# A change to a kernel

A Trainium2 kernel in Tile for eight cores. Each change is traced through the code before it is run; then its result is given, and at the end why.

## The inputs

From the reference program:

~~~python
D_MODEL = 1024
BATCH = 1
SEQ = 512
DEPTH = 1
GRID_W = 64
CTX_LEN = 256
SSD_HEAD_DIM = 64
SSD_INNER = D_MODEL
SSD_HEADS = SSD_INNER // SSD_HEAD_DIM
SSD_GROUPS = 4
SSD_STATE = 128
SSD_CHUNK = 128
D_CONV = 5
SSD_NORM_EPS = 1e-5
XBC_W = SSD_INNER + 2 * SSD_GROUPS * SSD_STATE
POOL_W = D_MODEL // 2
POOL_WINDOWS = (2, 4, 8, 16)
POOL_GROUPS = len(POOL_WINDOWS)
POOL_GW = POOL_W // POOL_GROUPS
GMLP_W = D_MODEL // 2
GMLP_GROUPS = 4
GMLP_GW = GMLP_W // GMLP_GROUPS
GMLP_CHUNK = 128
LN_EPS = 1e-5
N_BRANCH = 3
MOE_GROUPS = 4
EXPERTS_PER_GROUP = 4
N_EXPERTS = MOE_GROUPS * EXPERTS_PER_GROUP
MOE_TOP_K = 2
D_EXPERT = D_MODEL // 2
RMS_EPS = 1e-6
OFF_Z = 0
OFF_XBC = OFF_Z + SSD_INNER
OFF_DT = OFF_XBC + XBC_W
OFF_POOL = OFF_DT + 2 * SSD_HEADS
OFF_GMLP = OFF_POOL + POOL_W
OFF_GATE = OFF_GMLP + 2 * GMLP_W
PROJ_W = OFF_GATE + N_BRANCH * D_MODEL
kernel_name = 'hybrid_ssd_pool_gmlp_hmoe_dit'
F32 = jnp.float32
~~~

The reference program's inputs, by name, type and shape, before any split over the cores:

~~~text
x: bfloat16 [1, 512, 1024]
c: bfloat16 [1, 1024]
ctx: bfloat16 [1, 256, 1024]
c_ctx: bfloat16 [1024]
w_mod: bfloat16 [1, 1024, 6144]
b_mod: bfloat16 [1, 6144]
g_norm1: bfloat16 [1, 1024]
g_norm2: bfloat16 [1, 1024]
w_in: bfloat16 [1, 1024, 7712]
conv_w: bfloat16 [1, 5, 2048]
conv_b: bfloat16 [1, 2048]
dt_bias: bfloat16 [1, 2, 16]
a_log: bfloat16 [1, 2, 16]
d_skip: bfloat16 [1, 16]
ssd_norm_g: bfloat16 [1, 1024]
pool_w: bfloat16 [1, 4, 128, 128]
pool_scale: bfloat16 [1, 512]
gmlp_ln_g: bfloat16 [1, 512]
gmlp_ln_b: bfloat16 [1, 512]
gmlp_ws: bfloat16 [1, 4, 128, 128]
gmlp_bs: bfloat16 [1, 4, 128]
w_br_ssd: bfloat16 [1, 1024, 1024]
w_br_pool: bfloat16 [1, 512, 1024]
w_br_gmlp: bfloat16 [1, 512, 1024]
w_o: bfloat16 [1, 1024, 1024]
w_rg: bfloat16 [1, 1024, 4]
b_rg: bfloat16 [1, 4]
w_re: bfloat16 [1, 1024, 16]
b_re: bfloat16 [1, 16]
w_e_in: bfloat16 [1, 16, 1024, 1024]
w_e_out: bfloat16 [1, 16, 512, 1024]
g_final: bfloat16 [1024]
~~~

## The kernel

This version passes the check below. Parts that the changes do not touch are left out, as marked.

~~~python
import numpy as np
import ml_dtypes
from concourse import mybir
import concourse.bass as bass
ACT = mybir.ActivationFunctionType
ALU = mybir.AluOpType
AX = mybir.AxisListType
bf = mybir.dt.bfloat16
f32 = mybir.dt.float32
hf = mybir.dt.float16
i32 = mybir.dt.int32
u32 = mybir.dt.uint32
ALL = [list(range(8))]
DBG = None
OFF_Z, OFF_XBC = 0, 1024
OFF_DT = 3072
OFF_POOL = 3104
OFF_GMLP = 3616
OFF_GATE = 4640
CAP = 128
NEG_W = {0: 2, 1: 4, 2: 8, 3: 16}
def input_shard_spec():
    c8 = ("core_a", "core_b", "hbm")
    g4 = ("core_a", "core_b")
    return {
        "w_mod": (None, c8, None), "c": (None, c8), "c_ctx": (c8,),
        "w_e_in": (None, c8, None, None), "w_e_out": (None, c8, None, None),
        "gmlp_ws": (None, g4, None, None), "gmlp_bs": (None, g4, None), "pool_w": (None, g4, None, None),
        "pool_scale": (None, c8), "gmlp_ln_g": (None, c8), "gmlp_ln_b": (None, c8),
        "d_skip": (None, c8), "a_log": (None, None, c8), "dt_bias": (None, None, c8),
    }
def _box(n, w):
    pos = np.arange(n)
    lo = np.clip(pos - w // 2, 0, n)
    hi = np.clip(pos + (w - w // 2), 0, n)
    m = np.zeros((n, n))
    for i in range(n):
        m[i, lo[i]:hi[i]] = 1.0 / (hi[i] - lo[i])
    return m
def _pool_table():
    out = []
    for w in (2, 4, 8, 16):
        full = np.kron(_box(8, w), _box(64, w)) - np.eye(512)
        out.append(full.T)
    return np.stack(out).astype(np.float16)
def _consts():
    k = np.arange(128)
    tri_u = (k[:, None] <= k[None, :])
    tri_l = (k[:, None] >= k[None, :])
    tri_s = (k[:, None] < k[None, :])
    iota = np.broadcast_to(k[None, :], (128, 128))
    return np.concatenate([np.eye(128), tri_u, tri_l, tri_s, np.ones((128, 128)), iota], axis=1).astype(ml_dtypes.bfloat16)
def kernel(tc, ins, outs):
    nc = tc.nc
    V, S, G, T, SY = nc.vector, nc.scalar, nc.gpsimd, nc.tensor, nc.sync
    out = outs[0]
    cdram = nc.inline_tensor(_consts(), name="consts_tab")
    pdram = nc.inline_tensor(_pool_table(), name="pool_tab")
    with tc.sbuf_pool(name="sb", bufs=1) as sb, tc.tile_pool(name="wk", bufs=7) as wk, \
            tc.psum_pool(name="ps", bufs=8) as pp:
        def dump(name, ap, shape, dt=f32):
            if DBG is None:
                return
            d = nc.dram_tensor("dbg_" + name, list(shape), dt)
            DBG[name] = 1
            SY.dma_start(out=d[tuple(slice(None) for _ in shape)], in_=ap)
        tags = {"xt": "A", "wei0": "A", "wbs": "C", "hn": "C", "oall": "C", "wm2": "D", "prr": "D",
                "diag": "E", "xsl1": "E", "wm1": "G", "ysb1": "G", "cbm0": "H0", "h2": "H0", "cbm1": "H1", "x2": "H1",
                "wxs": "W0", "xoT": "W0", "wB": "W1", "x1s": "W1", "wC": "W2", "x1": "W2", "wz": "W3", "m2": "W3",
                "wpl": "W4", "m3": "W4", "rt": "W5", "m1": "W5", "xo": "W6", "h2n": "W6", "rab": "W7", "on": "W7",
                "ptab": "K", "selT1": "K", "xdt": "M", "sel1": "M",
                "xw": "N", "selw1": "N", "hs": "O", "x2g": "O", "tgr": "P", "sz": "P",
                "em0": "e0", "mg": "e0", "em1": "e1", "x1q": "e1", "em2": "e2", "h2b": "e2", "em3": "e3", "x2q": "e3",
                "ce0": "c0", "of": "c0", "ce1": "c1", "ysq": "c1", "ce2": "c2", "yg": "c2",
                "wbpg": "Z", "wei1": "Z", "wg": "Y", "weo0": "Y", "hT": "X", "weo1": "X", "wo": "O2", "part": "O2"}
        def st(shape, dt=bf, name=None):
            return sb.tile(list(shape), dt, name=name, tag=tags.get(name, name))
        def psf(shape=(128, 512), dt=f32):
            return pp.tile(list(shape), dt, name="ps", tag="ps")
        def copy_v(o, i):
            return V.tensor_copy(o, i)
        def copy_s(o, i):
            return S.activation(o, i, ACT.Copy)
        def gather_all(dst, src, n=1, pairs=None, stream=None, **pat):
            pairs = pairs or [(dst, src)]
            with tc.collective(replica_groups=ALL, shared_outs=[dst], sems=1, stream=stream) as cc:
                (recv,) = cc.sems
                tot = 0
                for o, i in pairs:
                    tot += cc.remote_dma_broadcast_einops(o, i, remote_sem=recv, **pat)
                cc.wait_inc(recv, tot, acquire=[dst])
        def rsqrt(o, x, name, shape):
            u = st(shape, f32, name="nu_" + name)
            ui = u[:].bitcast(i32)
            V.tensor_scalar(ui, x.bitcast(i32), 1, None, ALU.logical_shift_right)
            V.tensor_scalar(o.bitcast(i32), ui, -1.0, float(0x5F1FFFF9), ALU.mult, ALU.add)
            for a, b in ((0.703952253, 0.703952253 * 2.38924456), (0.5, 1.5)):
                V.tensor_tensor(u[:], o, o, ALU.mult)
                V.scalar_tensor_tensor(u[:], u[:], -a, x, ALU.mult, ALU.mult)
                V.scalar_tensor_tensor(o, u[:], b, o, ALU.add, ALU.mult)
        pid = SY.partition_id()
        vpid = V.partition_id()
        cst = st([128, 768], name="cst")
        stg = st([128, 128], name="stg")
        crow = wk.tile([1, 2, 128], bf, name="crow", tag="b")
        wm1 = st([128, 2048], name="wm1")
        xt = st([128, 6, 1024], name="xt")
        G.memset(stg[:], 0.0)
        S.dma_start(out=crow[:, 0, :], in_=ins["c"][0:1, :])
        S.dma_start(out=crow[:, 1, :], in_=ins["c_ctx"][:].rearrange("(o p) -> o p", o=1))
        SY.dma_start(out=wm1[:, 0:1024], in_=ins["w_mod"][0, :, 0:1024])
        SY.dma_start(out=wm1[:, 1024:2048], in_=ins["w_mod"][0, :, 1024:2048])
        S.dma_start(out=cst[:], in_=cdram[:, :])
        for j in range(2):
            SY.dma_start(out=xt[:, 2 * j:2 * j + 2, :], in_=ins["x"][0, 256 * j:256 * j + 256, :].rearrange("(j p) n -> p j n", p=128))
        SY.dma_start(out=xt[:, 4:6, :], in_=ins["ctx"][0].rearrange("(j p) n -> p j n", p=128))
        ident, m_u, m_l, m_s, ones_b, iota = (cst[:, 128 * i:128 * i + 128] for i in range(6))
        cb_off = (128 * pid, 1024 + 128 * (pid // 2), 1536 + 128 * (pid // 2))
        S.dma_start(out=stg[16:24, :], in_=ins["g_norm1"][0].rearrange("(k p) -> k p", p=128))
        S.dma_start(out=stg[48:96, :], in_=ins["b_mod"][0].rearrange("(k p) -> k p", p=128))
        for q in range(3):
            SY.dma_start(out=stg[5 * q:5 * q + 5, :], in_=ins["conv_w"][0, :, bass.ds(cb_off[q], 128)])
        S.dma_start(out=stg[15:16, 0:64], in_=ins["pool_scale"][0:1, :])
        S.dma_start(out=stg[24:32, :], in_=ins["g_norm2"][0].rearrange("(k p) -> k p", p=128))
        S.dma_start(out=stg[32:40, :], in_=ins["ssd_norm_g"][0].rearrange("(k p) -> k p", p=128))
        S.dma_start(out=stg[40:48, :], in_=ins["g_final"][:].rearrange("(k p) -> k p", p=128))
        def wslice(name, off, n):
            t = st([128, 8, n], name=name)
            SY.dma_start(out=t[:], in_=ins["w_in"][0, :, bass.ds(off, n)].rearrange("(k p) n -> p k n", p=128))
            return t
        wdt = st([128, 8, 32], name="wdt")
        SY.dma_start(out=wdt[:], in_=ins["w_in"][0, :, OFF_DT:OFF_DT + 32].rearrange("(k p) n -> p k n", p=128))
        dtb = st([128, 4], name="dtb")
        SY.dma_start(out=dtb[:], in_=ins["dt_bias"][0].rearrange("d h -> (d h)").unsqueeze(0).broadcast_to([128, 4]))
        alg = st([128, 4], name="alg")
        SY.dma_start(out=alg[:], in_=ins["a_log"][0].rearrange("d h -> (d h)").unsqueeze(0).broadcast_to([128, 4]))
        dsk = st([128, 2], name="dsk")
        SY.dma_start(out=dsk[:], in_=ins["d_skip"][0:1, :].broadcast_to([128, 2]))
        wxs = wslice("wxs", OFF_XBC + cb_off[0], 128)
        wB = wslice("wB", OFF_XBC + cb_off[1], 128)
        wC = wslice("wC", OFF_XBC + cb_off[2], 128)
        cbrow = st([1, 3, 128], name="cbrow")
        for q in range(3):
            SY.dma_start(out=cbrow[:, q, :], in_=ins["conv_b"][0:1, bass.ds(cb_off[q], 128)])
        wv = wslice("wv", OFF_GMLP + 512 + 64 * pid, 64)
        wz = wslice("wz", OFF_Z + 128 * pid, 128)
        wu = wslice("wu", OFF_GMLP + 64 * pid, 64)
        wpl = wslice("wpl", OFF_POOL + 128 * (pid // 2), 128)
        wst = st([128, 128], name="wst")
        SY.dma_start(out=wst[:], in_=ins["gmlp_ws"][0, 0])
        gbs = st([1, 128], name="gbs")
        SY.dma_start(out=gbs[:], in_=ins["gmlp_bs"][0, 0:1, :])
        lng = st([128, 64], name="lng")
        SY.dma_start(out=lng[:], in_=ins["gmlp_ln_g"][0:1, :].broadcast_to([128, 64]))
        lnb = st([128, 64], name="lnb")
        SY.dma_start(out=lnb[:], in_=ins["gmlp_ln_b"][0:1, :].broadcast_to([128, 64]))
        ptab = st([128, 4, 512], hf, name="ptab")
        SY.dma_start(out=ptab[:], in_=pdram[bass.ds(pid // 2, 1), :, :].rearrange("o (k p) n -> p (o k) n", p=128))
        pw = st([128, 64], name="pw")
        SY.dma_start(out=pw[:], in_=ins["pool_w"][0, 0, :, bass.ds(64 * (pid % 2), 64)])
        wg = wslice("wg", OFF_GATE + 384 * pid, 384)
        xo = st([64, 1024], name="xo")
        SY.dma_start(out=xo[:], in_=ins["x"][0, bass.ds(64 * pid, 64), :])
        wm2 = st([128, 4096], name="wm2")
        for h in range(8):
            SY.dma_start(out=wm2[:, 512 * h:512 * h + 512], in_=ins["w_mod"][0, :, 2048 + 512 * h:2560 + 512 * h])
        def bulk(dst, src, ks, p=128, base=0):
            for k in range(ks):
                for h in range(2):
                    SY.dma_start(out=dst[base:base + p, k, 512 * h:512 * h + 512], in_=src[p * k:p * k + p, 512 * h:512 * h + 512])
        wbpg = st([128, 8, 1024], name="wbpg")
        for k in range(0, 8, 2):
            for base, nm in ((0, "w_br_pool"), (64, "w_br_gmlp")):
                SY.dma_start(out=wbpg[base:base + 64, k:k + 2, :], in_=ins[nm][0, 64 * k:64 * k + 128, :].rearrange("(r p) n -> p r n", p=64))
        wbs = st([128, 8, 1024], name="wbs")
        bulk(wbs, ins["w_br_ssd"][0], 8)
        wo = st([128, 8, 1024], name="wo")
        bulk(wo, ins["w_o"][0], 8)
        wrb = st([128, 8, 20], name="wrb")
        SY.dma_start(out=wrb[:, :, 0:4], in_=ins["w_rg"][0].rearrange("(k p) n -> p k n", p=128))
        SY.dma_start(out=wrb[:, :, 4:20], in_=ins["w_re"][0].rearrange("(k p) n -> p k n", p=128))
        brow = st([1, 20], name="brow")
        SY.dma_start(out=brow[:, 0:4], in_=ins["b_rg"][0:1, :])
        SY.dma_start(out=brow[:, 4:20], in_=ins["b_re"][0:1, :])
        wei, weo = [], []
        def load_expert(e):
            wei.append(st([128, 8, 1024], name="wei%d" % e))
            weo.append(st([128, 4, 1024], name="weo%d" % e))
            bulk(wei[e], ins["w_e_in"][0, e], 8)
            bulk(weo[e], ins["w_e_out"][0, e], 4)
        identh = st([128, 128], hf, name="identh")
        G.tensor_copy(identh[:], ident)
        identh = identh[:]
        triu_f = st([128, 128], f32, name="triu_f")
        tril_f = st([128, 128], f32, name="tril_f")
        ones_f = st([128, 128], f32, name="ones_f")
        G.tensor_copy(triu_f[:], m_u)
        G.tensor_copy(tril_f[:], m_l)
        G.memset(ones_f[:], 1.0)
        ones_d = st([128, 128], name="ones_d")
        G.memset(ones_d[:], 1.0 / 1024.0)
        ln64 = st([128, 1], f32, name="ln64")
        G.memset(ln64[:], 4.1588830833596715)
        half = st([1, 512], name="half")
        G.memset(half[:], 0.5)
        one_r = st([1, 64], name="one_r")
        G.memset(one_r[:], 1.0)
        one_rf = st([1, 64], f32, name="one_rf")
        G.memset(one_rf[:], 1.0)
        ctan = wk.tile([1, 256], f32, name="ctan", tag="b")
        crf = crow[:].rearrange("o v p -> o (v p)")
        S.activation(ctan[:], crf, ACT.Tanh, scale=0.5)
        ch = wk.tile([1, 256], f32, name="ch", tag="b")
        V.tensor_scalar(ch[:], crf, 0.5, None, ALU.mult)
        csr = wk.tile([1, 2, 128], f32, name="csr", tag="b")
        V.scalar_tensor_tensor(csr[:].rearrange("o v p -> o (v p)"), ctan[:], 1.0, ch[:], ALU.add, ALU.mult)
        pcs = psf((128, 2))
        for v in range(2):
            T.matmul(pcs[:, v:v + 1], csr[:, v, :], one_rf[:, 0:1], start=True, stop=True)
        csil = st([128, 2], hf, name="csil")
        copy_v(csil[:], pcs[:])
        pm = psf((128, 16, 2))
        for m in range(16):
            T.matmul(pm[:, m, :], wm1[:, 128 * m:128 * m + 128], csil[:], start=(m == 0), stop=(m == 15), skip_group_check=True)
        snd1 = st([128, 32], f32, name="snd1")
        copy_v(snd1[:], pm[:].rearrange("p m v -> p (m v)"))
        rcv1 = st([128, 8, 32], f32, name="rcv1")
        gather_all(rcv1[:], snd1[:], stream="a", repeat="R p f -> S p R f")
        pps = psf((128, 96), bf)
        T.transpose(pps[:], stg[0:96, :], ident[0:96, 0:96])
        pc = st([128, 96], f32, name="pc")
        copy_v(pc[:], pps[:])
        diag = st([128, 15, 128], name="diag")
        for q in range(15):
            V.tensor_scalar(diag[:, q, :], ident, pc[:, q:q + 1], 0.5, ALU.mult, ALU.mult)
        dgd = st([128, 128], name="dgd")
        for h in range(2):
            V.tensor_scalar(dgd[64 * h:64 * h + 64, :], ident[64 * h:64 * h + 64, :], dsk[64 * h:64 * h + 64, h:h + 1], None, ALU.mult)
        mod1 = st([128, 16, 2], f32, name="mod1")
        V.tensor_reduce(mod1[:].rearrange("p m v -> p (m v)"), rcv1[:].rearrange("p r f -> p f r"), AX.X, ALU.add)
        V.tensor_tensor(mod1[:], mod1[:], pc[:, 48:64].unsqueeze(2).broadcast_to([128, 16, 2]), ALU.add)
        s1 = st([128, 8, 2], f32, name="s1")
        V.scalar_tensor_tensor(s1[:], mod1[:, 8:16, :], 1.0, pc[:, 16:24].unsqueeze(2).broadcast_to([128, 8, 2]), ALU.add, ALU.mult)
        ssq = st([128, 6], f32, name="ssq")
        rstd = st([128, 6], f32, name="rstd")
        xn = xt[:].bitcast(hf)
        for j in range(6):
            junk = wk.tile([128, 1024], bf, name="junk", tag="f")
            if j % 2 == 0:
                S.activation(junk[:], xt[:, j, :], ACT.Square, accum_out=ssq[:, j:j + 1])
            else:
                V.scalar_tensor_tensor(junk[:], xt[:, j, :], 1.0, xt[:, j, :], ALU.mult, ALU.mult, accum_out=ssq[:, j:j + 1])
        for lo, hi in ((0, 2), (2, 6)):
            V.tensor_scalar(ssq[:, lo:hi], ssq[:, lo:hi], 1.0 / 1024, 1e-6, ALU.mult, ALU.add)
            rsqrt(rstd[:, lo:hi], ssq[:, lo:hi], "x%d" % lo, [128, hi - lo])
            for j in range(lo, hi):
                if j % 2:
                    S.activation(xn[:, j, :], xt[:, j, :], ACT.Copy, scale=rstd[:, j:j + 1])
                else:
                    V.tensor_scalar(xn[:, j, :], xt[:, j, :], rstd[:, j:j + 1], None, ALU.mult)
        hT = st([128, 8, 768], hf, name="hT")
        for k in range(8):
            pt = psf((128, 768), hf)
            for j in range(6):
                T.transpose(pt[:, 128 * j:128 * j + 128], xn[:, j, 128 * k:128 * k + 128], identh)
            V.tensor_scalar(hT[:, k, 0:512], pt[:, 0:512], s1[:, k, 0:1], mod1[:, k, 0:1], ALU.mult, ALU.add)
            S.activation(hT[:, k, 512:768], pt[:, 512:768], ACT.Identity, bias=mod1[:, k, 1:2], scale=s1[:, k, 1:2])
        dump("hT", hT[:], (128, 8, 768), hf)
        def proj(w, lo, n, m=128, base=0):
            p = psf()
            for k in range(8):
                T.matmul(p[base:base + m, 0:n], w[:, k, :], hT[:, k, lo:lo + n], start=(k == 0), stop=(k == 7))
            return p
        pdt = psf((128, 6, 32))
        for c in range(6):
            for k in range(8):
                T.matmul(pdt[:, c, :], hT[:, k, 128 * c:128 * c + 128], wdt[:, k, :], start=(k == 0), stop=(k == 7))
        dtr = st([128, 6, 4], f32, name="dtr")
        for d in range(2):
            V.tensor_tensor(dtr[:, :, 2 * d:2 * d + 2], pdt[:, :, bass.ds(2 * vpid + 16 * d, 2)],
                            dtb[:, 2 * d:2 * d + 2].unsqueeze(1).broadcast_to([128, 6, 2]), ALU.add)
        dta = st([128, 24], f32, name="dta")
        dtl = st([128, 24], f32, name="dtl")
        dt = st([128, 6, 4], f32, name="dt")
        dtrf = dtr[:].rearrange("p c q -> p (c q)")
        S.activation(dta[:], dtrf, ACT.Abs)
        S.activation(dta[:], dta[:], ACT.Exp, scale=-1.0)
        S.activation(dtl[:], dta[:], ACT.Ln, bias=1.0)
        V.scalar_tensor_tensor(dt[:].rearrange("p c q -> p (c q)"), dtrf, 0.0, dtl[:], ALU.max, ALU.add)
        aex = st([128, 4], f32, name="aex")
        S.activation(aex[:], alg[:], ACT.Exp)
        la = st([128, 6, 4], f32, name="la")
        V.scalar_tensor_tensor(la[:], dt[:], -1.0, aex[:].unsqueeze(1).broadcast_to([128, 6, 4]), ALU.mult, ALU.mult)
        pw_ = psf((128, 2, 6, 4))
        T.matmul(pw_[:, 0, :, 0:2], triu_f[:], la[:, :, 0:2], start=True, stop=True)
        T.matmul(pw_[:, 0, :, 2:4], tril_f[:], la[:, :, 2:4], start=True, stop=True)
        T.matmul(pw_[:, 1, :, :], ones_f[:], la[:], start=True, stop=True)
        wv_s = st([128, 6, 4], f32, name="wv_s")
        copy_v(wv_s[:], pw_[:, 0])
        dec = st([128, 6, 4], f32, name="dec")
        S.activation(dec[:], pw_[:, 1], ACT.Exp)
        e1 = st([128, 6, 4], f32, name="e1")
        V.tensor_tensor(e1[:], pw_[:, 1], wv_s[:], ALU.subtract)
        S.activation(e1[:], e1[:], ACT.Exp)
        V.scalar_tensor_tensor(e1[:], e1[:], 1.0 / 64, dt[:], ALU.mult, ALU.mult)
        dump("dt", dt[:], (128, 6, 4))
        dump("w", wv_s[:], (128, 6, 4))
        rt = st([128, 4, 2, 4, 32], name="rt")
# ... lines 309 to 314 left out
        for q in range(3):
            V.tensor_copy(rt[:, :, 1, :, q], cur)
            V.tensor_scalar(rt[:, :, 0, :, 3 + q], rt[:, :, 1, :, q], -1.0, None, ALU.mult)
            if q < 2:
                V.tensor_tensor(res[:], cur, rt[:, :, 1, :, q], ALU.subtract)
                cur = res[:]
        prt = psf((128, 2, 4, 128), bf)
        for q in range(2):
            for c in range(4):
                T.transpose(prt[:, q, c, :], rt[:, c, q].rearrange("p h r -> p (h r)"), ident)
        rab = st([128, 2, 512], name="rab")
        copy_v(rab[:], prt[:].rearrange("p q c t -> p q (c t)"))
        def conv(pw_t, q, n, name):
            cbuf = wk.tile([128, n + 4], hf, name="cbuf", bufs=3)
# ... lines 329 to 335 left out
            th = wk.tile([128, 512], f32, name="th", tag="f")
# ... lines 337 to 341 left out
        BT = conv(proj(wB, 0, 512), 1, 512, "B")
        CT = conv(proj(wC, 0, 512), 2, 512, "C")
# ... lines 344 to 347 left out
        xsn = st([128, 6, 128], hf, name="xsn")
        Bn = st([128, 6, 128], hf, name="Bn")
        for src, srcc, dst in ((xsT, xsTc, xsn), (BT, BTc, Bn)):
            p = psf((128, 6, 128), hf)
            for c in range(6):
                s_ = src[:, 128 * c:128 * c + 128] if c < 4 else srcc[:, 128 * (c - 4):128 * (c - 4) + 128]
                T.transpose(p[:, c, :], s_, identh)
            copy_v(dst[:], p[:])
        def gelu2(o, pin, shape, name, lo=0):
            sl = slice(lo, shape[0] + lo)
            sq = wk.tile([128, 512], f32, name="gq", tag="f")
            q_ = sq[sl, 0:shape[1]]
            S.activation(q_, pin, ACT.Square, scale=0.2114592771)
            V.scalar_tensor_tensor(q_, q_, 1.0, pin, ALU.add, ALU.mult)
            S.activation(q_, q_, ACT.Tanh, scale=0.7978845608028654)
            V.scalar_tensor_tensor(o, q_, 1.0, pin, ALU.add, ALU.mult)
        pv = psf((128, 4, 64))
        for c in range(4):
            for k in range(8):
                T.matmul(pv[:, c, :], hT[:, k, 128 * c:128 * c + 128], wv[:, k, :], start=(k == 0), stop=(k == 7))
        va = st([128, 4, 64], f32, name="va")
        gelu2(va[:].rearrange("p c e -> p (c e)"), pv[:].rearrange("p c e -> p (c e)"), (128, 256), "v")
        vst = st([128, 2, 4], f32, name="vst")
        V.tensor_reduce(vst[:, 0, :], va[:], AX.X, ALU.add)
        vsq = wk.tile([128, 4, 64], f32, name="vsq", tag="f")
# ... lines 373 to 375 left out
        gather_all(vsr[:], vst[:].rearrange("p a b -> p (a b)"), stream="b", repeat="R p f -> S p R f")
        eM = []
        ce = []
        for hd in range(4):
            p = psf((128, 4, 128))
            b = 32 * hd
            for c in range(4):
                T.matmul(p[:, c, :], rab[b:b + 6, 0, 128 * c:128 * c + 128], rab[b:b + 6, 1, 128 * c:128 * c + 128], start=True, stop=True, tile_position=(b, 0))
            sg = wk.tile([128, 512], f32, name="sg", tag="f")
            V.tensor_scalar(sg[:], p[:].rearrange("p c i -> p (c i)"), 0.0, None, ALU.min)
            em = st([128, 4, 128], hf, name="em%d" % hd)
            S.activation(em[:].rearrange("p c i -> p (c i)"), sg[:], ACT.Exp)
            eM.append(em)
            p2 = psf()
            T.matmul(p2[:], rab[b:b + 3, 0, 0:128], rab[b:b + 3, 1, :], start=True, stop=True, tile_position=(b, 0))
            ec = wk.tile([128, 512], hf, name="ec", tag="b")
            S.activation(ec[:], p2[:], ACT.Exp, bias=ln64[:])
            cet = st([128, 512], hf, name="ce%d" % hd)
            V.tensor_tensor(cet[:], ec[:], CT[:], ALU.mult)
            ce.append(cet)
        pcb = psf((128, 4, 128))
        for c in range(4):
            T.matmul(pcb[:, c, :], BT[:, 128 * c:128 * c + 128], CT[:, 128 * c:128 * c + 128], start=True, stop=True)
        cbm = []
        for d in range(2):
            t = st([128, 4, 128], hf, name="cbm%d" % d)
            V.tensor_tensor(t[:], pcb[:], (m_u if d == 0 else m_l).unsqueeze(1).broadcast_to([128, 4, 128]), ALU.mult)
            cbm.append(t)
        for hd in range(4):
            V.tensor_tensor(eM[hd][:], eM[hd][:], cbm[hd // 2][:], ALU.mult)
        xdt = st([128, 4, 4, 64], hf, name="xdt")
        xw = st([128, 6, 4, 64], hf, name="xw")
        xsn4 = xsn[:].rearrange("p c (h q) -> p c h q", h=2)
        for d in range(2):
            V.tensor_tensor(xw[:, :, 2 * d:2 * d + 2, :], xsn4, e1[:, :, 2 * d:2 * d + 2].unsqueeze(3).broadcast_to([128, 6, 2, 64]), ALU.mult)
            V.tensor_tensor(xdt[:, :, 2 * d:2 * d + 2, :], xsn4[:, 0:4], dt[:, 0:4, 2 * d:2 * d + 2].unsqueeze(3).broadcast_to([128, 4, 2, 64]), ALU.mult)
        pst = {}
        for c in (4, 5, 0, 3, 1, 2):
            p = psf((128, 4, 64))
            T.matmul(p[:], Bn[:, c, :], xw[:, c].rearrange("p q e -> p (q e)"), start=True, stop=True)
            sS = wk.tile([128, 4, 64], f32, name="sS", tag="f")
            copy_s(sS[:], p[:])
            pst[c] = sS
        hs = st([128, 4, 4, 64], hf, name="hs")
        def upd(o, hprev, c, hd):
            V.scalar_tensor_tensor(o, hprev, dec[:, c, hd:hd + 1], pst[c][:, hd, :], ALU.mult, ALU.add)
        for hd in range(4):
            if hd < 2:
                upd(hs[:, 0, hd], pst[4][:, hd, :], 5, hd)
            else:
                upd(hs[:, 3, hd], pst[5][:, hd, :], 4, hd)
        for s_ in range(3):
            for hd in range(4):
                if hd < 2:
                    upd(hs[:, s_ + 1, hd], hs[:, s_, hd], s_, hd)
                else:
                    upd(hs[:, 2 - s_, hd], hs[:, 3 - s_, hd], 3 - s_, hd)
        py = psf()
        for h in range(2):
            r = slice(64 * h, 64 * h + 64)
            T.matmul(py[r, :], dgd[:, r], xsT[:], start=True, stop=False, skip_group_check=True)
            for c in range(4):
                cs = slice(128 * c, 128 * c + 128)
                for d in range(2):
                    hd = 2 * d + h
                    T.matmul(py[r, cs], xdt[:, c, hd, :], eM[hd][:, c, :], start=False, stop=False, skip_group_check=True)
                    T.matmul(py[r, cs], hs[:, c, hd, :], ce[hd][:, cs], start=False, stop=(d == 1), skip_group_check=True)
        pz = proj(wz, 0, 512)
        tz = wk.tile([128, 512], f32, name="th", tag="f")
        S.activation(tz[:], pz[:], ACT.Tanh, scale=0.5)
        sz = st([128, 512], f32, name="sz")
        V.scalar_tensor_tensor(sz[:], tz[:], 1.0, pz[:], ALU.add, ALU.mult)
# ... lines 448 to 459 left out
        V.scalar_tensor_tensor(vvar[:], vsum[:, 1, :], 1.0 / 512, vm2[:], ALU.mult, ALU.subtract)
        V.tensor_scalar(vvar[:], vvar[:], 0.0, None, ALU.max)
        V.tensor_scalar(vvar[:], vvar[:], 1.0, 4e-5, ALU.mult, ALU.add)
        vrs = st([128, 4], f32, name="vrs")
# ... lines 464 to 517 left out
        V.tensor_reduce(mod2[:], rcv2[:].rearrange("p r f -> p f r"), AX.X, ALU.add)
        V.tensor_tensor(mod2[:], mod2[:], pc[:, 64:96], ALU.add)
        g1h = st([128, 8], f32, name="g1h")
        V.tensor_scalar(g1h[:], mod2[:, 0:8], 0.5, None, ALU.mult)
        s2 = st([128, 8], f32, name="s2")
        V.scalar_tensor_tensor(s2[:], mod2[:, 16:24], 1.0, pc[:, 24:32], ALU.add, ALU.mult)
        pxo = psf((128, 8, 64), bf)
        for k in range(8):
            T.transpose(pxo[:, k, :], xo[:, 128 * k:128 * k + 128], ident[0:64, 0:64])
        xoT = st([128, 8, 64], f32, name="xoT")
        copy_v(xoT[:], pxo[:])
        def bc_t(col):
            return col.unsqueeze(2).broadcast_to([128, 8, 64])
        def bc_k(row):
            return row.unsqueeze(1).broadcast_to([128, 8, 64])
        pbp, pbg = psf((128, 8, 64)), psf((128, 8, 64))
        for kd in range(8):
# ... lines 535 to 544 left out
        V.tensor_tensor(m2[:], m2[:], m3[:], ALU.add)
        ysq = st([128, 8, 64], name="ysq")
        S.activation(ysq[:], yr[:], ACT.Square)
        yg = st([128, 8, 64], hf, name="yg")
        V.tensor_tensor(yg[:], yr[:], bc_t(pc[:, 32:40]), ALU.mult)
        def norm_bc(sq, eps, name):
            p = psf((128, 64))
            for k in range(8):
                T.matmul(p[:], ones_d[:], sq[:, k, :], start=(k == 0), stop=(k == 7))
            r = st([128, 64], f32, name=name)
            a = st([128, 64], f32, name=name + "_a")
            V.tensor_scalar(a[:], p[:], eps, None, ALU.add)
            rsqrt(r[:], a[:], name, [128, 64])
            return r
        rs_y = norm_bc(ysq, 1e-5 * 2.0 ** -28, "rs_y")
        tgr = st([128, 8, 64], f32, name="tgr")
        V.scalar_tensor_tensor(tgr[:], grv[:, 0:8, :], 1.0, bc_k(rs_y[:]), ALU.add, ALU.mult)
        pbs = psf((128, 8, 64))
        for kd in range(8):
            for r in range(8):
                T.matmul(pbs[:, kd, :], wbs[:, r, 128 * kd:128 * kd + 128], yg[:, r, :], start=(r == 0), stop=(r == 7))
# ... lines 566 to 575 left out
        V.tensor_tensor(x1[:], x1[:], xoT[:], ALU.add)
        dump("x1", x1[:], (128, 8, 64))
        x1q = st([128, 8, 64], name="x1q")
        S.activation(x1q[:], x1[:], ACT.Square)
        x1s = st([128, 8, 64], f32, name="x1s")
        V.tensor_tensor(x1s[:], x1[:], bc_t(s2[:]), ALU.mult)
        rs_2 = norm_bc(x1q, 1e-6, "rs_2")
        h2 = st([128, 8, 64], f32, name="h2")
        V.tensor_tensor(h2[:], x1s[:], bc_k(rs_2[:]), ALU.mult)
        V.tensor_tensor(h2[:], h2[:], bc_t(mod2[:, 8:16]), ALU.add)
        h2b = st([128, 8, 64], hf, name="h2b")
        copy_s(h2b[:], h2[:])
        ph = psf((64, 1024), hf)
        for k in range(8):
            T.transpose(ph[:, 128 * k:128 * k + 128], h2b[:, k, :], identh)
        h2n = st([64, 1024], hf, name="h2n")
        copy_s(h2n[:], ph[:])
        hn = st([128, 4, 1024], hf, name="hn")
        gather_all(hn[:], None, pairs=[(hn[:, j, :], h2n[16 * j:16 * j + 16, :]) for j in range(4)], stream="c", repeat="R p f -> S (R p) f")
# ... lines 595 to 599 left out
        for k in range(8):
            T.matmul(pr[:], h2[:, k, :], wrf[:, k, :], start=(k == 0), stop=False)
        T.matmul(pr[:], one_rf[:], brf[:], start=False, stop=True)
        lgt = st([64, 24], f32, name="lgt")
        G.memset(lgt[:, 20:24], -1e30)
        copy_v(lgt[:, 0:20], pr[:])
        lg8 = st([64, 8], f32, name="lg8")
        G.memset(lg8[:], -1e30)
# ... lines 608 to 676 left out
        most = nc.values_load(cmi[:], skip_runtime_bounds_check_because="only compared with a constant")
        part = st([128, 8, 512], hf, name="part")
        def moe_pass(number):
# ... lines 680 to 705 left out
            for e in range(2):
# ... lines 707 to 711 left out
                tt = wk.tile([128, 4, CAP], f32, name="tt", tag="f")
                S.activation(tt[:], pgt_[:], ACT.Tanh, scale=0.5)
                V.scalar_tensor_tensor(tt[:], tt[:], 1.0, pgt_[:], ALU.add, ALU.mult)
                hid = wk.tile([128, 4, CAP], hf, name="hid", tag="b")
                V.tensor_tensor(hid[:], tt[:], put_[:], ALU.mult)
                for n in range(2):
                    p = psf()
                    for f in range(4):
                        T.matmul(p[:], hid[:, f, :], weo[e][:, f, 512 * n:512 * n + 512], start=(f == 0), stop=(f == 3))
                    (copy_v if n else copy_s)(ysb[:, e, 512 * n:512 * n + 512], p[:])
            for kd in range(8):
                p = psf()
                for e in range(2):
                    T.matmul(p[:], ysb[:, e, 128 * kd:128 * kd + 128], selT[:, e].rearrange("c r j p -> c (r j p)"), start=(e == 0), stop=(e == 1))
                if first:
                    (copy_v if kd % 2 else copy_s)(part[:, kd, :], p[:])
                else:
                    V.tensor_tensor(part[:, kd, :], part[:, kd, :], p[:], ALU.add)
        moe_pass(0)
# ... lines 731 to 738 left out
        for hv in range(2):
            ks = slice(4 * hv, 4 * hv + 4)
            p = psf((128, 4, 64))
            for r in range(8):
                T.matmul(p[:], identh, prr[:, hv, r], start=(r == 0), stop=(r == 7))
            V.tensor_tensor(x2[:, ks], p[:], g2c[:, ks].unsqueeze(2).broadcast_to([128, 4, 64]), ALU.mult)
            V.tensor_tensor(x2[:, ks], x2[:, ks], x1[:, ks], ALU.add)
        x2q = st([128, 8, 64], name="x2q")
        S.activation(x2q[:], x2[:], ACT.Square)
        x2g = st([128, 8, 64], f32, name="x2g")
        V.tensor_tensor(x2g[:], x2[:], bc_t(pc[:, 40:48]), ALU.mult)
        rs_3 = norm_bc(x2q, 1e-6, "rs_3")
        of = st([128, 8, 64], name="of")
        V.tensor_tensor(of[:], x2g[:], bc_k(rs_3[:]), ALU.mult)
        po = psf((64, 1024), bf)
        for k in range(8):
            T.transpose(po[:, 128 * k:128 * k + 128], of[:, k, :], ident)
        on = st([64, 1024], name="on")
        copy_v(on[:, 0:512], po[:, 0:512])
        copy_s(on[:, 512:1024], po[:, 512:1024])
        oall = st([64, 8, 1024], name="oall")
        gather_all(oall[:], on[:], stream="a", repeat="R p f -> S p R f")
        SY.dma_start(out=out[0].rearrange("(r p) n -> p r n", p=64), in_=oall[:])
~~~

## The check

Each version is built for the chip and then run in the instruction-level simulator with its race detector on. The run must end, and the outputs must be finite and agree with the reference within bounds. A version can fail by a data race, a semaphore race, a deadlock, NaN or inf, wrong values, a read of memory that it has not written, or a refusal by the build. The simulator fills memory that was never written with NaN and refuses most reads of bytes that still belong to an earlier tile. Tile gives a tile its slot at its first write; tiles of one tag take their slots in the order in which the code first writes them, while other ready work may be reordered; a deadlock over slots is found when the kernel is built. The race detector takes semaphore waits and drains, with what follows from them, as order. Queue order serves between TensorE's matmuls and transposes, except in the row-tile case below; on another engine it does not order a compute instruction's write after an earlier compute instruction's read, whatever the distance. It also counts as data races, when nothing orders them, two engines on one PSUM bank and 32-partition quadrant, reads included; two matmuls from different row tiles of one tiling mode into one bank and quadrant; and two Pool instructions in which different Q7 cores both read or both write the same 16 partitions, the cores being counted from each operand's start partition. A wait on an engine's compute instruction covers its earlier compute instructions. Most reads of SBUF or PSUM bytes last written under another tensor's name are refused, padding included.

## Change 1, to the kernel above

~~~diff
--- before.py
+++ after.py
@@ -102,28 +102,28 @@
         vpid = V.partition_id()
         cst = st([128, 768], name="cst")
         stg = st([128, 128], name="stg")
-        crow = wk.tile([1, 2, 128], bf, name="crow", tag="b")
+        ccol = st([128, 2], name="ccol")
         wm1 = st([128, 2048], name="wm1")
         xt = st([128, 6, 1024], name="xt")
+        S.preload_act_table_set("natural_log_exp_and_others")
         G.memset(stg[:], 0.0)
-        S.dma_start(out=crow[:, 0, :], in_=ins["c"][0:1, :])
-        S.dma_start(out=crow[:, 1, :], in_=ins["c_ctx"][:].rearrange("(o p) -> o p", o=1))
-        SY.dma_start(out=wm1[:, 0:1024], in_=ins["w_mod"][0, :, 0:1024])
-        SY.dma_start(out=wm1[:, 1024:2048], in_=ins["w_mod"][0, :, 1024:2048])
-        S.dma_start(out=cst[:], in_=cdram[:, :])
+        S.dma_start(out=ccol[:, 0:1], in_=ins["c"][0, :].rearrange("(p o) -> p o", o=1))
+        S.dma_start(out=ccol[:, 1:2], in_=ins["c_ctx"][:].rearrange("(p o) -> p o", o=1))
+        SY.dma_start(out=wm1[:], in_=ins["w_mod"][0, :, 0:2048])
         for j in range(2):
             SY.dma_start(out=xt[:, 2 * j:2 * j + 2, :], in_=ins["x"][0, 256 * j:256 * j + 256, :].rearrange("(j p) n -> p j n", p=128))
+        S.dma_start(out=cst[:], in_=cdram[:, :])
         SY.dma_start(out=xt[:, 4:6, :], in_=ins["ctx"][0].rearrange("(j p) n -> p j n", p=128))
         ident, m_u, m_l, m_s, ones_b, iota = (cst[:, 128 * i:128 * i + 128] for i in range(6))
         cb_off = (128 * pid, 1024 + 128 * (pid // 2), 1536 + 128 * (pid // 2))
-        S.dma_start(out=stg[16:24, :], in_=ins["g_norm1"][0].rearrange("(k p) -> k p", p=128))
+        SY.dma_start(out=stg[16:24, :], in_=ins["g_norm1"][0].rearrange("(k p) -> k p", p=128))
         S.dma_start(out=stg[48:96, :], in_=ins["b_mod"][0].rearrange("(k p) -> k p", p=128))
         for q in range(3):
             SY.dma_start(out=stg[5 * q:5 * q + 5, :], in_=ins["conv_w"][0, :, bass.ds(cb_off[q], 128)])
-        S.dma_start(out=stg[15:16, 0:64], in_=ins["pool_scale"][0:1, :])
-        S.dma_start(out=stg[24:32, :], in_=ins["g_norm2"][0].rearrange("(k p) -> k p", p=128))
-        S.dma_start(out=stg[32:40, :], in_=ins["ssd_norm_g"][0].rearrange("(k p) -> k p", p=128))
-        S.dma_start(out=stg[40:48, :], in_=ins["g_final"][:].rearrange("(k p) -> k p", p=128))
+        SY.dma_start(out=stg[15:16, 0:64], in_=ins["pool_scale"][0:1, :])
+        SY.dma_start(out=stg[24:32, :], in_=ins["g_norm2"][0].rearrange("(k p) -> k p", p=128))
+        SY.dma_start(out=stg[32:40, :], in_=ins["ssd_norm_g"][0].rearrange("(k p) -> k p", p=128))
+        SY.dma_start(out=stg[40:48, :], in_=ins["g_final"][:].rearrange("(k p) -> k p", p=128))
         def wslice(name, off, n):
             t = st([128, 8, n], name=name)
             SY.dma_start(out=t[:], in_=ins["w_in"][0, :, bass.ds(off, n)].rearrange("(k p) n -> p k n", p=128))
@@ -194,6 +194,9 @@
         triu_f = st([128, 128], f32, name="triu_f")
         tril_f = st([128, 128], f32, name="tril_f")
         ones_f = st([128, 128], f32, name="ones_f")
+        neg = st([128, 2, 128], name="neg")
+        for d in range(2):
+            G.tensor_scalar(neg[:, d, :], m_u if d else m_l, 30000.0, -30000.0, ALU.mult, ALU.add)
         G.tensor_copy(triu_f[:], m_u)
         G.tensor_copy(tril_f[:], m_l)
         G.memset(ones_f[:], 1.0)
@@ -201,24 +204,23 @@
         G.memset(ones_d[:], 1.0 / 1024.0)
         ln64 = st([128, 1], f32, name="ln64")
         G.memset(ln64[:], 4.1588830833596715)
+        eps6 = st([128, 1], f32, name="eps6")
+        G.memset(eps6[:], 1e-6)
+        epsy = st([128, 1], f32, name="epsy")
+        G.memset(epsy[:], 1e-5 * 2.0 ** -28)
         half = st([1, 512], name="half")
         G.memset(half[:], 0.5)
         one_r = st([1, 64], name="one_r")
         G.memset(one_r[:], 1.0)
         one_rf = st([1, 64], f32, name="one_rf")
         G.memset(one_rf[:], 1.0)
-        ctan = wk.tile([1, 256], f32, name="ctan", tag="b")
-        crf = crow[:].rearrange("o v p -> o (v p)")
-        S.activation(ctan[:], crf, ACT.Tanh, scale=0.5)
-        ch = wk.tile([1, 256], f32, name="ch", tag="b")
-        V.tensor_scalar(ch[:], crf, 0.5, None, ALU.mult)
-        csr = wk.tile([1, 2, 128], f32, name="csr", tag="b")
-        V.scalar_tensor_tensor(csr[:].rearrange("o v p -> o (v p)"), ctan[:], 1.0, ch[:], ALU.add, ALU.mult)
-        pcs = psf((128, 2))
-        for v in range(2):
-            T.matmul(pcs[:, v:v + 1], csr[:, v, :], one_rf[:, 0:1], start=True, stop=True)
+        cs1 = st([128, 2], f32, name="cs1")
+        V.tensor_scalar(cs1[:], ccol[:], -1.0, 80.0, ALU.mult, ALU.min)
+        S.activation(cs1[:], cs1[:], ACT.Exp)
+        V.tensor_scalar(cs1[:], cs1[:], 1.0, None, ALU.add)
+        V.reciprocal(cs1[:], cs1[:])
         csil = st([128, 2], hf, name="csil")
-        copy_v(csil[:], pcs[:])
+        V.tensor_tensor(csil[:], cs1[:], ccol[:], ALU.mult)
         pm = psf((128, 16, 2))
         for m in range(16):
             T.matmul(pm[:, m, :], wm1[:, 128 * m:128 * m + 128], csil[:], start=(m == 0), stop=(m == 15), skip_group_check=True)
@@ -232,10 +234,10 @@
         copy_v(pc[:], pps[:])
         diag = st([128, 15, 128], name="diag")
         for q in range(15):
-            V.tensor_scalar(diag[:, q, :], ident, pc[:, q:q + 1], 0.5, ALU.mult, ALU.mult)
+            G.tensor_scalar(diag[:, q, :], ident, pc[:, q:q + 1], 0.5, ALU.mult, ALU.mult)
         dgd = st([128, 128], name="dgd")
         for h in range(2):
-            V.tensor_scalar(dgd[64 * h:64 * h + 64, :], ident[64 * h:64 * h + 64, :], dsk[64 * h:64 * h + 64, h:h + 1], None, ALU.mult)
+            G.tensor_scalar(dgd[64 * h:64 * h + 64, :], ident[64 * h:64 * h + 64, :], dsk[64 * h:64 * h + 64, h:h + 1], None, ALU.mult)
         mod1 = st([128, 16, 2], f32, name="mod1")
         V.tensor_reduce(mod1[:].rearrange("p m v -> p (m v)"), rcv1[:].rearrange("p r f -> p f r"), AX.X, ALU.add)
         V.tensor_tensor(mod1[:], mod1[:], pc[:, 48:64].unsqueeze(2).broadcast_to([128, 16, 2]), ALU.add)
@@ -243,28 +245,34 @@
         V.scalar_tensor_tensor(s1[:], mod1[:, 8:16, :], 1.0, pc[:, 16:24].unsqueeze(2).broadcast_to([128, 8, 2]), ALU.add, ALU.mult)
         ssq = st([128, 6], f32, name="ssq")
         rstd = st([128, 6], f32, name="rstd")
-        xn = xt[:].bitcast(hf)
         for j in range(6):
             junk = wk.tile([128, 1024], bf, name="junk", tag="f")
             if j % 2 == 0:
                 S.activation(junk[:], xt[:, j, :], ACT.Square, accum_out=ssq[:, j:j + 1])
             else:
                 V.scalar_tensor_tensor(junk[:], xt[:, j, :], 1.0, xt[:, j, :], ALU.mult, ALU.mult, accum_out=ssq[:, j:j + 1])
-        for lo, hi in ((0, 2), (2, 6)):
-            V.tensor_scalar(ssq[:, lo:hi], ssq[:, lo:hi], 1.0 / 1024, 1e-6, ALU.mult, ALU.add)
-            rsqrt(rstd[:, lo:hi], ssq[:, lo:hi], "x%d" % lo, [128, hi - lo])
+        drs = st([128, 6, 128], hf, name="drs")
+        for lo, hi in ((0, 2), (2, 4), (4, 6)):
+            S.activation(rstd[:, lo:hi], ssq[:, lo:hi], ACT.Ln, bias=eps6[:], scale=1.0 / 1024)
+            S.activation(rstd[:, lo:hi], rstd[:, lo:hi], ACT.Exp, scale=-0.5)
             for j in range(lo, hi):
-                if j % 2:
-                    S.activation(xn[:, j, :], xt[:, j, :], ACT.Copy, scale=rstd[:, j:j + 1])
-                else:
-                    V.tensor_scalar(xn[:, j, :], xt[:, j, :], rstd[:, j:j + 1], None, ALU.mult)
+                V.tensor_scalar(drs[:, j, :], ident, rstd[:, j:j + 1], None, ALU.mult)
         hT = st([128, 8, 768], hf, name="hT")
         for k in range(8):
-            pt = psf((128, 768), hf)
-            for j in range(6):
-                T.transpose(pt[:, 128 * j:128 * j + 128], xn[:, j, 128 * k:128 * k + 128], identh)
-            V.tensor_scalar(hT[:, k, 0:512], pt[:, 0:512], s1[:, k, 0:1], mod1[:, k, 0:1], ALU.mult, ALU.add)
-            S.activation(hT[:, k, 512:768], pt[:, 512:768], ACT.Identity, bias=mod1[:, k, 1:2], scale=s1[:, k, 1:2])
+            pt = psf()
+            for j in range(4):
+                T.matmul(pt[:, 128 * j:128 * j + 128], xt[:, j, 128 * k:128 * k + 128], drs[:, j, :], start=True, stop=True)
+            if k % 2:
+                V.tensor_scalar(hT[:, k, 0:512], pt[:], s1[:, k, 0:1], mod1[:, k, 0:1], ALU.mult, ALU.add)
+            else:
+                S.activation(hT[:, k, 0:512], pt[:], ACT.Identity, bias=mod1[:, k, 0:1], scale=s1[:, k, 0:1])
+        for k in range(0, 8, 2):
+            pt = psf((128, 2, 256))
+            for q in range(2):
+                for j in range(2):
+                    T.matmul(pt[:, q, 128 * j:128 * j + 128], xt[:, 4 + j, 128 * (k + q):128 * (k + q) + 128], drs[:, 4 + j, :], start=True, stop=True)
+            V.tensor_scalar(hT[:, k, 512:768], pt[:, 0], s1[:, k, 1:2], mod1[:, k, 1:2], ALU.mult, ALU.add)
+            S.activation(hT[:, k + 1, 512:768], pt[:, 1], ACT.Identity, bias=mod1[:, k + 1, 1:2], scale=s1[:, k + 1, 1:2])
         dump("hT", hT[:], (128, 8, 768), hf)
         def proj(w, lo, n, m=128, base=0):
             p = psf()
@@ -283,7 +291,7 @@
         dtl = st([128, 24], f32, name="dtl")
         dt = st([128, 6, 4], f32, name="dt")
         dtrf = dtr[:].rearrange("p c q -> p (c q)")
-        S.activation(dta[:], dtrf, ACT.Abs)
+        V.scalar_tensor_tensor(dta[:], dtrf, -1.0, dtrf, ALU.mult, ALU.max)
         S.activation(dta[:], dta[:], ACT.Exp, scale=-1.0)
         S.activation(dtl[:], dta[:], ACT.Ln, bias=1.0)
         V.scalar_tensor_tensor(dt[:].rearrange("p c q -> p (c q)"), dtrf, 0.0, dtl[:], ALU.max, ALU.add)
@@ -379,12 +387,11 @@
         for hd in range(4):
             p = psf((128, 4, 128))
             b = 32 * hd
+            T.matmul(p[:], neg[:, hd // 2, :], ident.unsqueeze(1).broadcast_to([128, 4, 128]), start=True, stop=False, skip_group_check=True)
             for c in range(4):
-                T.matmul(p[:, c, :], rab[b:b + 6, 0, 128 * c:128 * c + 128], rab[b:b + 6, 1, 128 * c:128 * c + 128], start=True, stop=True, tile_position=(b, 0))
-            sg = wk.tile([128, 512], f32, name="sg", tag="f")
-            V.tensor_scalar(sg[:], p[:].rearrange("p c i -> p (c i)"), 0.0, None, ALU.min)
+                T.matmul(p[:, c, :], rab[b:b + 6, 0, 128 * c:128 * c + 128], rab[b:b + 6, 1, 128 * c:128 * c + 128], start=False, stop=(c == 3), tile_position=(b, 0), skip_group_check=True)
             em = st([128, 4, 128], hf, name="em%d" % hd)
-            S.activation(em[:].rearrange("p c i -> p (c i)"), sg[:], ACT.Exp)
+            S.activation(em[:], p[:], ACT.Exp)
             eM.append(em)
             p2 = psf()
             T.matmul(p2[:], rab[b:b + 3, 0, 0:128], rab[b:b + 3, 1, :], start=True, stop=True, tile_position=(b, 0))
@@ -396,34 +403,34 @@
         pcb = psf((128, 4, 128))
         for c in range(4):
             T.matmul(pcb[:, c, :], BT[:, 128 * c:128 * c + 128], CT[:, 128 * c:128 * c + 128], start=True, stop=True)
-        cbm = []
-        for d in range(2):
-            t = st([128, 4, 128], hf, name="cbm%d" % d)
-            V.tensor_tensor(t[:], pcb[:], (m_u if d == 0 else m_l).unsqueeze(1).broadcast_to([128, 4, 128]), ALU.mult)
-            cbm.append(t)
+        cbs = st([128, 4, 128], hf, name="cbm0")
+        copy_s(cbs[:], pcb[:])
         for hd in range(4):
-            V.tensor_tensor(eM[hd][:], eM[hd][:], cbm[hd // 2][:], ALU.mult)
+            V.tensor_tensor(eM[hd][:], eM[hd][:], cbs[:], ALU.mult)
         xdt = st([128, 4, 4, 64], hf, name="xdt")
         xw = st([128, 6, 4, 64], hf, name="xw")
         xsn4 = xsn[:].rearrange("p c (h q) -> p c h q", h=2)
         for d in range(2):
-            V.tensor_tensor(xw[:, :, 2 * d:2 * d + 2, :], xsn4, e1[:, :, 2 * d:2 * d + 2].unsqueeze(3).broadcast_to([128, 6, 2, 64]), ALU.mult)
-            V.tensor_tensor(xdt[:, :, 2 * d:2 * d + 2, :], xsn4[:, 0:4], dt[:, 0:4, 2 * d:2 * d + 2].unsqueeze(3).broadcast_to([128, 4, 2, 64]), ALU.mult)
+            (G if d else V).tensor_tensor(xw[:, :, 2 * d:2 * d + 2, :], xsn4, e1[:, :, 2 * d:2 * d + 2].unsqueeze(3).broadcast_to([128, 6, 2, 64]), ALU.mult)
+            G.tensor_tensor(xdt[:, :, 2 * d:2 * d + 2, :], xsn4[:, 0:4], dt[:, 0:4, 2 * d:2 * d + 2].unsqueeze(3).broadcast_to([128, 4, 2, 64]), ALU.mult)
         pst = {}
-        for c in (4, 5, 0, 3, 1, 2):
-            p = psf((128, 4, 64))
-            T.matmul(p[:], Bn[:, c, :], xw[:, c].rearrange("p q e -> p (q e)"), start=True, stop=True)
-            sS = wk.tile([128, 4, 64], f32, name="sS", tag="f")
-            copy_s(sS[:], p[:])
-            pst[c] = sS
+        s45 = st([128, 4, 64], f32, name="s45")
+        for pr_ in ((4, 5), (0, 3), (1, 2)):
+            p = psf((128, 2, 4, 64))
+            for i, c in enumerate(pr_):
+                T.matmul(p[:, i], Bn[:, c, :], xw[:, c].rearrange("p q e -> p (q e)"), start=True, stop=True)
+                pst[c] = p[:, i]
+            if pr_[0] == 4:
+                copy_s(s45[:, 0:2], p[:, 0, 0:2])
+                copy_s(s45[:, 2:4], p[:, 1, 2:4])
         hs = st([128, 4, 4, 64], hf, name="hs")
         def upd(o, hprev, c, hd):
             V.scalar_tensor_tensor(o, hprev, dec[:, c, hd:hd + 1], pst[c][:, hd, :], ALU.mult, ALU.add)
         for hd in range(4):
             if hd < 2:
-                upd(hs[:, 0, hd], pst[4][:, hd, :], 5, hd)
+                upd(hs[:, 0, hd], s45[:, hd], 5, hd)
             else:
-                upd(hs[:, 3, hd], pst[5][:, hd, :], 4, hd)
+                upd(hs[:, 3, hd], s45[:, hd], 4, hd)
         for s_ in range(3):
             for hd in range(4):
                 if hd < 2:
@@ -552,11 +559,10 @@
             for k in range(8):
                 T.matmul(p[:], ones_d[:], sq[:, k, :], start=(k == 0), stop=(k == 7))
             r = st([128, 64], f32, name=name)
-            a = st([128, 64], f32, name=name + "_a")
-            V.tensor_scalar(a[:], p[:], eps, None, ALU.add)
-            rsqrt(r[:], a[:], name, [128, 64])
+            S.activation(r[:], p[:], ACT.Ln, bias=eps[:])
+            S.activation(r[:], r[:], ACT.Exp, scale=-0.5)
             return r
-        rs_y = norm_bc(ysq, 1e-5 * 2.0 ** -28, "rs_y")
+        rs_y = norm_bc(ysq, epsy, "rs_y")
         tgr = st([128, 8, 64], f32, name="tgr")
         V.scalar_tensor_tensor(tgr[:], grv[:, 0:8, :], 1.0, bc_k(rs_y[:]), ALU.add, ALU.mult)
         pbs = psf((128, 8, 64))
@@ -579,7 +585,7 @@
         S.activation(x1q[:], x1[:], ACT.Square)
         x1s = st([128, 8, 64], f32, name="x1s")
         V.tensor_tensor(x1s[:], x1[:], bc_t(s2[:]), ALU.mult)
-        rs_2 = norm_bc(x1q, 1e-6, "rs_2")
+        rs_2 = norm_bc(x1q, eps6, "rs_2")
         h2 = st([128, 8, 64], f32, name="h2")
         V.tensor_tensor(h2[:], x1s[:], bc_k(rs_2[:]), ALU.mult)
         V.tensor_tensor(h2[:], h2[:], bc_t(mod2[:, 8:16]), ALU.add)
@@ -747,7 +753,7 @@
         S.activation(x2q[:], x2[:], ACT.Square)
         x2g = st([128, 8, 64], f32, name="x2g")
         V.tensor_tensor(x2g[:], x2[:], bc_t(pc[:, 40:48]), ALU.mult)
-        rs_3 = norm_bc(x2q, 1e-6, "rs_3")
+        rs_3 = norm_bc(x2q, eps6, "rs_3")
         of = st([128, 8, 64], name="of")
         V.tensor_tensor(of[:], x2g[:], bc_k(rs_3[:]), ALU.mult)
         po = psf((64, 1024), bf)
~~~

### Trace

1. The diff in order.
- `crow` (tag "b") becomes `ccol` [128,2] bf16. `preload_act_table_set` is added. `wm1` loads in one DMA, and some `stg` loads move from S to SY.
- `neg` [128,2,128] bf16, `eps6` and `epsy` are new, all written by Pool.
- The SiLU of `c` goes through `cs1` (Exp, reciprocal); `pcs` goes.
- `diag` (15 ops) and `dgd` (2 ops) move from V to G.
- rsqrt of `ssq` becomes Ln/Exp. `drs` [128,6,128] fp16 holds scaled identities, and transposes become matmuls into f32 banks.
- `dta` abs moves to V.
- The `neg` matmul opens the bank of the `em` logits; `sg` goes.
- `cbm0/1` become one `cbs` under name "cbm0".
- `xw` (d=1) and both halves of `xdt` move to G.
- `pst` stays in PSUM, three banks, with `s45` [128,4,64] f32.
- `norm_bc` takes an eps tile and uses Ln/Exp.

2. Do the `ccol` loads and SiLU hold? `c` has 128 elements per core, so `"(p o) -> p o"` gives [128,1] for each column. `cs1` = min(-c, 80); exp(80) is about 5.5e34, finite in fp32; adding 1 and taking the reciprocal gives the sigmoid, and `V.tensor_tensor(csil[:], cs1[:], ccol[:], ALU.mult)` gives SiLU. Both columns of `ccol` are written before the first read. `one_rf` keeps later readers. Closed.

3. Do the moved `stg` DMAs lose order against `G.memset(stg[:], 0.0)`? They remain writes to one tile, and the semaphores for write after write are generated per tile access. The rows 16:24, 15:16, 24:48 are unchanged. The queue change alters no byte.

4. Is `neg` the right mask way round? The matmul gives p[j,i] = sum over k of neg[k,j]·ident[k,i] = neg[i,j]. For hd = 0 and 1 (d=0), `m_u if d else m_l` picks m_l, so neg[i,j] = 0 for i >= j and about -30000 otherwise. The old mask was m_u[j,i], true for j <= i. Same set. For hd = 2, 3, m_u[i,j] is i <= j, matching m_l[j,i]. Masked exponents underflow to 0, and kept ones are non-positive up to rounding, so dropping the min is harmless.

5. Does the shared bank of that sum survive? The first matmul, start=True, writes 4 x 128 = 512 fp32 columns, one bank, and sets every bit. The four `tile_position=(b, 0)` matmuls with start=False each add on 128 columns. The first spans all 128 rows; the others use K=6 in a 32-row tile at b = 0, 32, 64 or 96. The check names two row tiles of one tiling mode; a full-array matmul and a 32-row tile are of different modes, and the four share one row tile. The sum is right; a small doubt remains over order across the mode switch.

6. `cbs`: before, the two masked copies together carried every entry of `pcb` in fp16, so the unmasked fp16 copy has no new magnitude. Masked `eM` is 0 times a finite number. Tag H0 still passes from "cbm0" to `h2`; H1 has only `x2`. Closed.

7. `hT`: out[m,n] = sum over tokens of xt[t,m]·drs[t,n] = x·rstd, transposed. For k=0, j=0..3 fill columns 0..511 of one bank; the start flags clear bits only, and nothing accumulates there. The context pairs (128,2,256) f32 fill one bank: k=0 writes q=0 columns 0:256 and q=1 columns 256:512; the last, k=6, covers 6 and 7. V reads `pt[:, 0]` while S reads `pt[:, 1]` in one bank: a collision? The Trainium skill's PSUM page counts read against read as one, but same-bank pairs of two engines within one tensor are serialized automatically. Closed. bf16 with fp16 operands is two 16-bit dtypes, as `wm1` with `csil` is.

8. `pst` in PSUM: for hd=0, `upd(hs[:, 0, hd], s45[:, hd], 5, hd)` reads s45 (SBUF), `dec` (SBUF) and pst[5] (PSUM): one PSUM input, legal for V. `s45[:, 0:2]` comes from chunk 4, `s45[:, 2:4]` from chunk 5, as the old seeds did. For s_=0 chunks 0 and 3 are used; s_=1 chunks 1 and 2; s_=2 chunks 2 and 1. At most three banks of 8 are held while `hs` is formed; the scan needs no later bank to finish, so no slot cycle arises.

9. `norm_bc`: `eps6` and `epsy` are [128,1] f32, memset on Pool before use; Ln then Exp(-0.5·) is the inverse root. `epsy`, about 3.7e-14, is a normal fp32 number. `dta` = max(-x, x) is the absolute value. Added storage is about 3 KiB, with about 1.5 KiB of `nu_`/`_a` tiles going; the total cannot be formed because parts are left out.

10. The moved Pool work. `xw` and `xdt` use SBUF operands from partition 0, so core k serves 16k..16k+15 throughout. `diag` likewise: each of its 15 instructions reads `ident` over 128 partitions, so partitions 64..79 are read by core 4 and 112..127 by core 7.

11. `dgd` is different: `G.tensor_scalar(dgd[64 * h:64 * h + 64, :], ident[64 * h:64 * h + 64, :], ...)`. For h=0 the operands start at 0 and cores 0..3 read partitions 0..63. For h=1 they start at 64; counted from the start partition, core 0 reads 64..79 and core 3 reads 112..127 of `ident`. So core 0 in `dgd` h=1 and core 4 in `diag` q=14 both read partitions 64..79 of the same bytes. The check counts that as a race unless ordered.

12. Does anything order them? Two reads give no dependency, so no wait is generated between them. `dgd` h=1 needs `cst` and `dsk`, both DMA; its output goes to a new tile. `diag` needs `pc`, from V, which came from a TensorE transpose of `stg`; that chain covers the early `stg` memset but not `dgd`. If the scheduler issues `dgd` before `diag`, the same pair stands reversed. `G.tensor_copy(identh[:], ident)` reads all 128 partitions by the full core map too, and is likewise unordered with `dgd` h=1. The Trainium skill's GPSIMD page says consecutive Pool instructions are no barrier between the Q7 cores, so queue order does not help. On V, before the change, no Q7 core was concerned. The suspicion stands.

13. Weighing: the arithmetic of the changes holds where printed. The `dgd` h=1 read of `ident[64:128]` against the full-height Pool reads of `ident` is unordered on any schedule and comes early. The mode switch in step 5 is a weaker doubt of the same class. The forecast is a data race reported on Pool.

Verdict before the run: it fails with a data race (chance of passing: 17 in 100).

### Result

The version passed the check.

## Why change 1 passed

A near version was refused by the build:

~~~text
AssertionError: scalar_tensor_tensor: in0 and in1 cannot both be in PSUM; an instruction reads at most one non-scalar input from PSUM (copy one to SBUF first)
~~~

From that version to this one:

~~~diff
--- before.py
+++ after.py
@@ -292,5 +292,5 @@
         dt = st([128, 6, 4], f32, name="dt")
         dtrf = dtr[:].rearrange("p c q -> p (c q)")
-        V.tensor_scalar(dta[:], dtrf, 0.0, None, ALU.abs_max)
+        V.scalar_tensor_tensor(dta[:], dtrf, -1.0, dtrf, ALU.mult, ALU.max)
         S.activation(dta[:], dta[:], ACT.Exp, scale=-1.0)
         S.activation(dtl[:], dta[:], ACT.Ln, bias=1.0)
@@ -415,4 +415,5 @@
             G.tensor_tensor(xdt[:, :, 2 * d:2 * d + 2, :], xsn4[:, 0:4], dt[:, 0:4, 2 * d:2 * d + 2].unsqueeze(3).broadcast_to([128, 4, 2, 64]), ALU.mult)
         pst = {}
+        s45 = st([128, 4, 64], f32, name="s45")
         for pr_ in ((4, 5), (0, 3), (1, 2)):
             p = psf((128, 2, 4, 64))
@@ -420,4 +421,7 @@
                 T.matmul(p[:, i], Bn[:, c, :], xw[:, c].rearrange("p q e -> p (q e)"), start=True, stop=True)
                 pst[c] = p[:, i]
+            if pr_[0] == 4:
+                copy_s(s45[:, 0:2], p[:, 0, 0:2])
+                copy_s(s45[:, 2:4], p[:, 1, 2:4])
         hs = st([128, 4, 4, 64], hf, name="hs")
         def upd(o, hprev, c, hd):
@@ -425,7 +429,7 @@
         for hd in range(4):
             if hd < 2:
-                upd(hs[:, 0, hd], pst[4][:, hd, :], 5, hd)
+                upd(hs[:, 0, hd], s45[:, hd], 5, hd)
             else:
-                upd(hs[:, 3, hd], pst[5][:, hd, :], 4, hd)
+                upd(hs[:, 3, hd], s45[:, hd], 4, hd)
         for s_ in range(3):
             for hd in range(4):
~~~

The place most easily broken is the start of the scan, now that `pst[c] = p[:, i]` leaves the chunk states in PSUM. In the near version `upd(hs[:, 0, hd], pst[4][:, hd, :], 5, hd)` made `hprev` a PSUM view of chunk 4 and `pst[c][:, hd, :]` a PSUM view of chunk 5. The message refuses exactly that: `in0` and `in1` both in PSUM. It names no pair; hd=0 with chunks 4 and 5 is the likely first. The PSUM page of the Trainium skill gives the same limit and says that a second such input reads as zeros on the chip.

Here `copy_s(s45[:, 0:2], p[:, 0, 0:2])` and `copy_s(s45[:, 2:4], p[:, 1, 2:4])` put chunk 4 for hd 0, 1 and chunk 5 for hd 2, 3 into SBUF. Every later `hprev` is a slice of `hs`, also SBUF, so each `upd` has one PSUM input. In the `dta` line both inputs are `dtrf`, a view of the SBUF tile `dtr`.

The Pool reads of `ident` passed the detector. No printed line shows a wait between them; one generated by the framework is likely.

The trace in hindsight. Step 12 went wrong: "Two reads give no dependency, so no wait is generated between them." That was an assumption about the framework, which supplies all semaphores and could order Pool instructions whose Q7 cores meet on the same partitions. No printed code shows that such a wait is missing. Step 13 then raised it to a race "on any schedule", which the run contradicts.

The core count in step 11 is right: for `dgd` h=1, starting at 64, core 0 takes partitions 64..79, which core 4 takes in `diag`. The hazard is real on the chip if unordered. What ordered the pair is not visible, so the run settles only that the detector saw no race.

The weaker doubt in step 5, the full-array `neg` matmul followed by 32-row tiles in one bank, is in the passing version too and was not reported. Step 8 closed the one-PSUM-input rule correctly.

To carry over. When a change leaves intermediate results in PSUM instead of copying them to SBUF, check every two-tensor VectorE instruction that reads them, the first step of a recurrence above all, for a second PSUM input. Overlapping Q7 cores make a race only if the pair is unordered, so do not call it certain while the framework generates the waits.
